# A change to a kernel

A Trainium2 kernel in raw Bass. Each change is traced through the code before it is run; then its result is given, and at the end why.

## The inputs

From the reference program:

~~~python
D_MODEL = 1024
BATCH = 1
SEQ = 512
DEPTH = 2
DEC_BATCH = 1
DEC_SEQ = 32
PAST_LEN = 512
CHUNK = 64
Q_BLOCK = 128
HEAD_DIM = 64
FOX_HEADS = 8
DIFF_HEADS = 4
RWKV_HEADS = 8
FOX_W = FOX_HEADS * HEAD_DIM
DIFF_W = DIFF_HEADS * 2 * HEAD_DIM
RWKV_W = RWKV_HEADS * HEAD_DIM
BRANCH_W = 512
N_BRANCH = 3
DECAY_LORA = 64
AAA_LORA = 64
GATE_LORA = 128
RWKV_IN = 3 * RWKV_W + DECAY_LORA + AAA_LORA + GATE_LORA
ROT_DIM = HEAD_DIM // 4
ROPE_THETA = 500000.0
N_MEM = 256
XATTN_HEADS = 4
XATTN_HEAD_DIM = 128
XATTN_W = XATTN_HEADS * XATTN_HEAD_DIM
FFN_HIDDEN = -(-8 * D_MODEL // (3 * 256)) * 256
IN_SPLITS = (FOX_W, FOX_W, FOX_W, FOX_HEADS, DIFF_W, DIFF_W, DIFF_W, RWKV_IN, N_BRANCH * D_MODEL)
IN_WIDTH = sum(IN_SPLITS)
RWKV_SPLITS = (RWKV_W, RWKV_W, RWKV_W, DECAY_LORA, AAA_LORA, GATE_LORA)
FORGET_BIAS_MEAN = 2.0
RMS_EPS = 1e-6
RWKV_GN_EPS = 64e-5
kernel_name = 'hybrid_fox_diff_rwkv7_stream_step'
~~~

The reference program's inputs, by name, type and shape:

~~~text
x_prompt: float32 [1, 512, 1024]
x_sample: float32 [1, 32, 1024]
mem_prompt: float32 [1, 256, 1024]
cache_fox_k: float32 [2, 1, 512, 8, 64]
cache_fox_v: float32 [2, 1, 512, 8, 64]
cache_fox_logf: float32 [2, 1, 512, 8]
cache_diff_k: float32 [2, 1, 512, 4, 2, 64]
cache_diff_v: float32 [2, 1, 512, 4, 128]
state_rwkv: float32 [2, 1, 8, 64, 64]
state_rwkv_shift: float32 [2, 1, 1792]
cache_mem_k: float32 [2, 1, 256, 4, 128]
cache_mem_v: float32 [2, 1, 256, 4, 128]
norm_mix_pre: float32 [2, 1024]
norm_mix_post: float32 [2, 1024]
w_in: float32 [2, 1024, 7944]
fox_forget_bias: float32 [2, 8]
diff_lambda: float32 [2, 4, 64]
diff_subln: float32 [2, 128]
rwkv_mu: float32 [2, 1792]
rwkv_w0: float32 [2, 512]
rwkv_w2: float32 [2, 64, 512]
rwkv_a0: float32 [2, 512]
rwkv_a2: float32 [2, 64, 512]
rwkv_g2: float32 [2, 128, 512]
rwkv_kk_scale: float32 [2, 512]
rwkv_ka: float32 [2, 512]
rwkv_rk: float32 [2, 8, 64]
rwkv_ln_gain: float32 [2, 512]
rwkv_ln_bias: float32 [2, 512]
w_branch: float32 [2, 3, 512, 1024]
w_out: float32 [2, 1024, 1024]
norm_x_pre: float32 [2, 1024]
norm_x_post: float32 [2, 1024]
norm_mem: float32 [2, 1024]
w_xq: float32 [2, 1024, 512]
w_xkv: float32 [2, 1024, 1024]
w_xo: float32 [2, 512, 1024]
norm_ffn_pre: float32 [2, 1024]
norm_ffn_post: float32 [2, 1024]
w_ffn_in: float32 [2, 1024, 5632]
w_ffn_out: float32 [2, 2816, 1024]
~~~

## The kernel

This version passes the check below. Parts that the changes do not touch are left out, as marked.

~~~python
from contextlib import ExitStack
import math
import numpy as np
import concourse.bass as bass
from concourse import mybir
F32 = mybir.dt.float32
BF16 = mybir.dt.bfloat16
F32R = mybir.dt.float32r
ACT = mybir.ActivationFunctionType
ALU = mybir.AluOpType
AX = mybir.AxisListType
ds = bass.ds
D_MODEL, SEQ, DEPTH, DEC_SEQ, PAST = 1024, 512, 2, 32, 512
CHUNK, HEAD_DIM, FOX_HEADS, DIFF_HEADS, RWKV_HEADS = 64, 64, 8, 4, 8
# ... lines 15 to 19 left out
P = 128
T = SEQ + DEC_SEQ
HT = T // 2
# ... lines 23 to 35 left out
FORGET_AT = 2
# ... lines 37 to 58 left out
R_FQ, R_FK, R_FV, R_DQ, R_DK, R_DV = (i * 512 for i in range(6))
# ... lines 60 to 72 left out
for _name, _w in (("norm_mix_pre", 8), ("norm_mix_post", 8), ("norm_x_pre", 8), ("norm_x_post", 8), ("norm_mem", 8),
                  ("norm_ffn_pre", 8), ("norm_ffn_post", 8), ("rwkv_mu", 14), ("rwkv_w0", 4), ("rwkv_a0", 4),
                  ("rwkv_kk_scale", 4), ("rwkv_ka", 4), ("rwkv_rk", 4), ("rwkv_ln_gain", 4), ("rwkv_ln_bias", 4),
                  ("diff_subln", 1), ("state_rwkv_shift", 14)):
# ... lines 77 to 85 stand in the diff
GROUP = 32
DIFF_TILES = (4, 0, 1, 2, 3)
RW_LOADS = 10
def constants():
# ... lines 90 to 93 left out
    put("ident", np.eye(P))
# ... lines 95 to 106 left out
    same = r // 16 == s // 16
# ... lines 108 to 123 left out
def build_program(nc, A, C_const, C_rope, O):
    (y_prompt, y_sample, p_fox_k, p_fox_v, p_fox_logf, p_diff_k, p_diff_v, p_state, p_shift, p_mem_k, p_mem_v,
# ... lines 126 to 132 stand in the diff
        def twins(name, shape):
# ... lines 134 to 139 stand in the diff
        hT, hTR = twins("hT", [P, KM, T])
        ring = sb("ring", [P, RING, 8, P])
        WHI = sb("WHI", [P, 2, 8, P], F32R)
        WLO = sb("WLO", [P, 2, 8, P], F32R)
        brT, brTR = twins("brT", [P, 12, T])
        CB = sb("CB", [P, NCONST])
        identb = sb("identb", [P, P], BF16)
        mfoxb = sb("mfoxb", [P, P], BF16)
# ... lines 148 to 152 left out
        lam4 = sb("lam4", [P, 4, HEAD_DIM])
        lamp = sb("lamp", [P, 2, HEAD_DIM])
        VR = sb("VR", [P, P])
        PLF = sb("PLF", [P, 4, 8])
# ... lines 157 to 163 stand in the diff
        def vec(name, i):
            return VT[:, _v[name] + i:_v[name] + i + 1]
        def bank_on(b):
            return PS[:, b:min(b + 2, 8), :].rearrange("p a n -> p (a n)")
# ... lines 168 to 175 left out
        def carver(start=0):
            at = [start]
            def carve(*dims, of=U):
# ... lines 179 to 185 stand in the diff
                return v.rearrange(f"p ({names}) -> p {names}", **{"abc"[i]: d for i, d in enumerate(dims)})
            return carve
        cv = carver(0)
        SQ, RS = cv(KM, T), cv(T)
        xtok = cv(5, D_MODEL)
        FOX_BUF = 2 * T + 2 * (T + PAST) + 2 * T + 2 * (4 + 9 + 5) * HEAD_DIM
        cv = carver(FOX_BUF)
        EST = cv(4, T)
        AF = cv(T)
# ... lines 195 to 214 stand in the diff
        ESTL = carver(NU - KM * T - 4 * HT)(4, HT)
        XHI, XLO = brTR[:, 0:KM, :], carver(max(PAST_IN, 2 * FOX_BUF))(KM, T, of=UR)
        RSI = carver(max(PAST_IN, 2 * FOX_BUF) + KM * T)(T)
        FG = carver(max(PAST_IN, 2 * FOX_BUF) + KM * T + T)(T)
        cv = carver(0)
        ROPE = cv(2, T)
        DTMP, DST = cv(T), cv(3, 8)
# ... lines 222 to 231 left out
        cv = carver(FOX_BUF + 2 * T + PAST + T + (4 + 9 + 5) * P)
# ... lines 233 to 239 left out
        LO = carver(3 * TP + 5 * TP + 9 * 4 * CHUNK + 36 * CHUNK * 2 + 18 * CHUNK)(12, T)
        cv = carver(0)
# ... lines 242 to 244 left out
        BE, KH = cv(9, CHUNK), cv(9, CHUNK)
# ... lines 246 to 260 left out
        cv = carver(KM * T + T)
        YT, YL = cv(KM, T), carver(KM * T + T)(KM, T, of=UR)
# ... lines 263 to 270 left out
        cv = carver(KM * T + T)
        MKV = cv(2, 2 * 512)
        CKT, CVT = cv(2, 512), cv(2, 512)
# ... lines 274 to 280 left out
        cv = carver(0)
        GH, GL = cv(KF, T, of=UR), cv(KF, T, of=UR)
        cv = carver(2 * KF * T)
# ... lines 284 to 289 left out
        cv = carver(KM * T + T)
# ... lines 291 to 302 left out
        est_stored, est_free = [sem(f"est_stored{i}") for i in range(4)], sem("est_free")
# ... lines 304 to 307 left out
        lf_step, lf_turned, lf_put, lf_stored, dc_ready = (
            sem(n) for n in ("lf_step", "lf_turned", "lf_put", "lf_stored", "dc_ready"))
        plf_loaded = sem("plf_loaded")
        fx_loaded = [[sem(f"fx_loaded{b}{h}") for h in range(2)] for b in range(2)]
        fx_stored = [sem("fx_stored0"), sem("fx_stored1")]
        fx_scaled, fx_scores, fx_max, fx_exp, fx_norm, fx_turned, fx_put, fx_out, fx_evac = (
# ... lines 314 to 327 left out
        rw_mm, rw_ev, rw_eva = ([sem(f"rw_{n}{g}") for g in range(3)] for n in ("mm", "ev", "eva"))
# ... lines 329 to 333 left out
        fx_rows, shift_stored, lo_w_loaded = (
            sem(n) for n in ("fx_rows", "shift_stored", "lo_w_loaded"))
# ... lines 336 to 353 left out
        def _(sp):
# ... lines 355 to 362 left out
            for l in range(DEPTH):
                n = [0]
                def unit(name, row, kn, col, use, width=P, branch=None):
                    pos = n[0] % RING
                    n[0] += 1
                    sp.wait_ge(*last_use[pos])
                    last_use[pos] = use
                    if branch is not None:
                        src = A[name][ds(l, 1), branch:branch + 1].rearrange("l i (k p) n -> p (l i k) n", p=P)
                    else:
                        src = A[name][ds(l, 1)].rearrange("l (k p) n -> p (l k) n", p=P)
                    sp.dma_start(ring[:, pos, 0:kn, 0:width],
                                 src[:, row:row + kn, col:col + width]).then_inc(slot_loaded[pos], 16)
                load = sp.dma_start
                def after_phase(k):
                    sp.wait_ge(bar, (l * NBAR + k + 1) * 4)
                def branch_loads():
                    def fox_loads(it):
                        g = l * 4 + it
# ... lines 382 to 402 stand in the diff
                        rows = lambda r: proj_d[ds(it * 256 + (r + P * h), P), :]
                        n = 8 + 2 * it + h
                        for i in range(2):
                            sp.wait_ge(late_stored[2 * n % 4 + i], 16 * (l * (N_LATE // 2) + n // 2 + 1))
                        sp.wait_ge(df_free[h], g + 1)
                        load(DQ[h], rows(R_DQ)).then_inc(s, 16)
                        load(DK[h][:, 0:T], rows(R_DK)).then_inc(s, 16)
                        load(DVR[h], rows(R_DV)).then_inc(s, 16)
                        load(DPK[h], A["cache_diff_k"][ds(l, 1), :, :, ds(it * 2 + h, 1), :, :]
# ... lines 412 to 417 left out
                    for it in range(FOX_HEADS // 2):
                        if it < 3:
                            fox_loads(it + 1)
                        else:
                            for h in range(2):
                                sp.wait_ge(fx_free[h], l * 4 + 5)
# ... lines 424 to 533 left out
        def _(pe):
# ... lines 535 to 649 left out
            for l in range(DEPTH):
# ... lines 651 to 674 left out
                for v in range(FORGET_AT + 1, N_IN):
# ... lines 676 to 685 left out
                    if v == FORGET_AT + 3:
# ... lines 687 to 689 left out
                        tr(PS[0:DEC_SEQ, 7, 32:40], AF[0:8, SEQ:T], ident[0:8, 0:8]).then_inc(lf_turned, 1)
                def late(s):
                    n, h, k0 = s // 4, s % 4 // 2, s % 2 * 4
                    v = V_LATE + n
                    if k0 == 0:
                        if h == 0:
                            pe.wait_ge(split_done, l * SPLITS + v + 2)
                        pe.wait_ge(late_evac, l * 2 * N_LATE + 2 * n + h + 1)
                    for k in range(k0, k0 + 4):
                        xhi, xlo = of_h_split(k)
                        whi, wlo = (w[:, v % 2, k, :] for w in (WHI, WLO))
                        for i, (w, x) in enumerate(((whi, xhi), (whi, xlo), (wlo, xhi))):
                            ins = mm(PS[:, 7, 0:HT], w, half(x, h), start=(k == 0 and i == 0), stop=(k == 7 and i == 2))
                    if k0 == 4:
                        ins.then_inc(late_done, 1)
                pe.wait_ge(lf_put, l + 1)
                late(0)
                pe.wait_ge(tile_freed_act, l * TILES + G_IN + N_IN + 4)
                pe.wait_ge(tile_freed_dve, l * TILES + G_IN + N_IN + 4)
                for it in range(FOX_HEADS // 2):
# ... lines 710 to 803 stand in the diff
                        s0 = 4 * 12 + 14 * (2 * it + h)
                        if (it, h) == (0, 0):
                            late(s0)
                        pe.wait_ge(df_loaded[h], (g + 1) * 16 * 5)
                        for i, src in enumerate((DQ[h], DK[h])):
# ... lines 809 to 819 left out
                            if i == 0 and (it, h) == (0, 0):
                                late(s0 + 1)
                                pe.wait_ge(fx_evac, l * 8 + 10)
# ... lines 823 to 945 left out
                for it in range(RWKV_HEADS // 4):
                    for p in range(2):
# ... lines 948 to 977 left out
                        def stage(s, gr):
# ... lines 979 to 989 left out
                            B, K, A, AR = (lambda c: BE[:, ch(c), :], lambda c: KH[:, ch(c), :],
# ... lines 991 to 1210 left out
        def _(act):
            def f(out, in_, func, **kw):
                return act.activation(out, in_, func, **kw)
            def copy(out, in_):
                return act.copy(out, in_)
# ... lines 1216 to 1264 left out
            for l in range(DEPTH):
# ... lines 1266 to 1278 left out
                for v, j in enumerate(IN_ORDER):
# ... lines 1280 to 1291 left out
                    else:
                        act.wait_ge(est_free, l * 12 + e + 1)
# ... lines 1294 to 1300 left out
                    if v == FORGET_AT + 4:
                        act.wait_ge(lf_turned, 2 * l + 2)
                        copy(LFT[:, 0:4, :].rearrange("p a b -> p (a b)"), PS[:, 7, 0:32])
                        copy(LFT[0:DEC_SEQ, 4, :], PS[0:DEC_SEQ, 7, 32:40])
                        act.drain().then_inc(lf_put, 1)
                def late_put(q):
                    act.wait_ge(late_free, l * 2 * N_LATE + q + 1)
                    act.wait_ge(late_done, l * 2 * N_LATE + q + 1)
                    copy(ESTL[:, q % 4, :], PS[:, 7, 0:HT]).then_inc(late_evac, 1)
                for it in range(FOX_HEADS // 2):
# ... lines 1311 to 1333 stand in the diff
                        i = FOX_TILES[k][1]
                        b = next_job()
# ... lines 1336 to 1353 stand in the diff
                        act.wait_ge(df_turned, g * 18 + 9 * h + 1)
                        copy(DVT[h][:, 0:4, :].rearrange("p a b -> p (a b)"), PS[:, 4, :]).then_inc(df_put, 1)
                        act.wait_ge(df_turned, g * 18 + 9 * h + 2)
                        copy(DK[h][:, T:T + PAST], PS[:, 5, :]).then_inc(df_put, 1)
                        q0 = 24 + 7 * (2 * it + h)
                        late_put(q0)
# ... lines 1360 to 1366 left out
                        for k in range(7):
                            if k < 5:
                                i = DIFF_TILES[k]
                                m, n = (P, (i + 1) * P) if i < 4 else (DEC_SEQ, T)
                                for c in range(2):
                                    act.wait_ge(df_max, g * 20 + 10 * h + 2 * k + c + 1)
                                    f(DPB[0:m, k % 3, c, 0:n], diff_scores(k, c)[0:m, 0:n], ACT.Exp,
                                      bias=DST[0:m, k % 3, c:c + 1], accum_out=DST[0:m, k % 3, 2 + c:3 + c])
# ... lines 1375 to 1420 left out
                for p in range(4):
                    for i in range(3):
                        j = 3 * p + i
                        act.wait_ge(lo_done, l * 12 + j + 1)
                        for s in range(2):
                            src, to = PS[:, 2 * (j % 3) + s, 0:HT], half(LO[:, 4 * i + p, :], s)
# ... lines 1427 to 1608 left out
        def _(dve):
# ... lines 1610 to 1723 left out
            ident = const("ident")
# ... lines 1725 to 1732 left out
            for l in range(DEPTH):
# ... lines 1734 to 1752 left out
                for v, j in enumerate(IN_ORDER):
# ... lines 1754 to 1764 left out
                    dve.wait_ge(est_free, l * 12 + e + 1)
# ... lines 1766 to 1775 left out
                    e += 1
# ... lines 1777 to 1784 stand in the diff
                        dve.wait_ge(plf_loaded, (l + 1) * 48)
                        tt(lamp[:, :, :], lam4[:, 0:4:2, :], lam4[:, 1:4:2, :], ALU.mult)
                        dve.drain()
                        dve.tensor_reduce(small[:, 12:14], lamp[:, :, :], AX.X, ALU.add)
# ... lines 1789 to 1791 left out
                        tt(small[:, 16:17], small[:, 15:16], small[:, 14:15], ALU.subtract)
# ... lines 1793 to 1800 left out
                    if v == FORGET_AT + 2:
                        dve.wait_ge(lf_turned, 2 * l + 1)
                        copy(LFX[0:8, T:T + PAST], PS[0:8, 6, :])
                        copy(LFX[0:8, 0:T], AF[0:8, :])
                        dve.drain()
                        dve.tensor_tensor_scan(DC[0:8, 0:SEQ], ones_row[:, 0:SEQ], LFX[0:8, 0:SEQ], 0.0, ALU.mult, ALU.add)
                    if v == FORGET_AT + 3:
                        dve.tensor_tensor_scan(DC[0:8, T:T + PAST], ones_row[:, 0:PAST], LFX[0:8, T:T + PAST], 0.0,
                                               ALU.mult, ALU.add)
                        dve.drain()
# ... lines 1811 to 1817 stand in the diff
                    split_unit(l, V_LATE + n + 2)
# ... lines 1819 to 1864 stand in the diff
                    for h in range(2):
                        for i, x in enumerate((DQ[h], DK[h])):
# ... lines 1867 to 2287 left out
        def _(pool):
            dma = pool.dma_start
            def wait(sem_, value):
                pool.wait_ge(sem_, value)
# ... lines 2292 to 2295 left out
            for l in range(DEPTH):
                for name, row in _v.items():
                    a = A[name][ds(l, 1)]
                    n = NVEC_OF[name]
                    if name == "rwkv_rk":
                        src = a.rearrange("l (r h) d -> (l r) (h d)", r=4)
                    elif name == "state_rwkv_shift":
                        src = a.rearrange("l b (r c) -> (l b r) c", c=P)
                    else:
                        src = a.rearrange("l (r c) -> (l r) c", c=P)
# ... lines 2306 to 2313 left out
                wait(vec_loaded, (l + 1) * 16 * 17)
                wait(plf_loaded, (l + 1) * 48)
                phase_end(pool, l, 0)
                def est_kept(e):
                    wait(est_stored[e % 4], 16 * (l * 3 + e // 4 + 1))
                    pool.sem_inc(est_free, 1)
                e = 0
                for v, j in enumerate(IN_ORDER):
                    if j is None:
                        continue
                    wait(tile_freed_act, l * TILES + G_IN + v + 5)
                    wait(tile_freed_dve, l * TILES + G_IN + v + 5)
                    dma(proj_d[j * P:(j + 1) * P, :], EST[:, e % 4, :]).then_inc(est_stored[e % 4], 16)
# ... lines 2327 to 2336 stand in the diff
                        dma(s_fox_logf[ds(l, 1)].rearrange("l b t h -> (l b t) h"), LFT[0:DEC_SEQ, 4, :]) \
                            .then_inc(lf_stored, 16)
                for e in (10, 11):
                    est_kept(e)
                def late_kept(q):
                    wait(late_stored[q % 4], 16 * (l * (N_LATE // 2) + q // 4 + 1))
                    pool.sem_inc(late_free, 1)
                def late_store(q):
                    wait(late_evac, l * 2 * N_LATE + q + 2)
                    r, h = (12 + LATE_ORDER[q // 2]) * P, q % 2
                    dma(proj_d[r:r + P, h * HT:(h + 1) * HT], ESTL[:, q % 4, :]).then_inc(late_stored[q % 4], 16)
                    if q >= 2:
# ... lines 2349 to 2366 stand in the diff
                    for h in range(2):
                        q0 = 24 + 7 * (2 * it + h)
                        late_store(q0)
                        wait(df_put, g * 18 + 9 * h + 4)
                        dma(p_diff_v[ds(l, 1), :, :, ds(it * 2 + h, 1), :]
                            .rearrange("l b (t p) h d -> p (l b t h) d", p=P), DVT[h][:, 0:4, :]) \
                            .then_inc(df_stored[h], 16)
                        dma(s_diff_v[ds(l, 1), :, :, ds(it * 2 + h, 1), :].rearrange("l b t h d -> (l b t h) d"),
                            DVT[h][0:DEC_SEQ, 4, :]).then_inc(df_stored[h], 16)
# ... lines 2376 to 2383 left out
                        wait(df_evac, g * 2 + h + 2)
                        wait(df_stored[h], (g + 1) * 64)
# ... lines 2386 to 2446 left out
            for b in range(5):
                pool.wait_ge(end_put, b + 1)
                to = y_prompt[0, b * P:(b + 1) * P, 0:512] if b < 4 else y_sample[0, :, 0:512]
# ... lines 2450 to 2463 left out
def kernel(**inputs):
# ... lines 2465 to 2475 left out
    for name, a in zip(("const", "rope"), constants()):
        arrays[f"in_{name}_dram"] = a
        tables.append(nc.dram_tensor(f"in_{name}_dram", a.shape, _mybir.dt.from_np(a.dtype), kind="ExternalInput").ap())
    outs = [nc.dram_tensor(f"out_{i}_dram", shape, _mybir.dt.float32, kind="ExternalOutput").ap()
            for i, shape in enumerate(_OUTS)]
# ... lines 2481 to 2483 left out
~~~

## The check

Each version is built for the chip and then run in the instruction-level simulator with its race detector on. The run must end, and the outputs must be finite and agree with the reference within bounds. A version can fail by a data race, a semaphore race, a deadlock, NaN or inf, wrong values, a read of memory that it has not written, or a refusal by the build. The simulator fills memory that was never written with NaN and refuses most reads of bytes that still belong to an earlier tile.

## Change 1, to the kernel above

~~~diff
--- before.py
+++ after.py
@@ -77,9 +77,14 @@
     _v[_name], NVEC_OF[_name] = _n, _w
     _n += _w
 NVEC = _n
-FOX_TILES = ((0, 0), (1, 0), (0, 4), (0, 1), (1, 1), (1, 4), (0, 2), (1, 2), (0, 3), (1, 3))
-FOX_SLOT = (0, 1, 4, 2, 3, 5, 0, 1, 2, 3)
-FOX_VALUES = {4: (0, 1), 7: (3, 4), 8: (2, 5), 10: (6, 7), 12: (8, 9)}
+FOX_TILES = ((0, 0), (1, 0), (None, 4), (0, 1), (1, 1), (0, 2), (1, 2), (0, 3), (1, 3))
+N_FT = len(FOX_TILES)
+FOX_BANK = (0, 1, 2, 0, 1, 2, 3, 0, 1)
+FOX_SLOT = (0, 1, 4, 2, 3, 0, 1, 2, 3)
+FOX_FIRST = 4
+FOX_JOBS = FOX_FIRST + N_FT
+PIECES = 3
+PIECES_IN = 9
 X_TILES = ((None, 4),) + tuple((h, i) for h in range(4) for i in range(4))
 N_XT = len(X_TILES)
 N_XTURN = 8 + N_XT
@@ -126,7 +131,7 @@
      s_fox_k, s_fox_v, s_fox_logf, s_diff_k, s_diff_v, s_state, s_shift) = O
     proj_d = nc.dram_tensor("proj_scratch", (R_END, T), F32).ap()
     gate_d = nc.dram_tensor("gate_scratch", (3 * D_MODEL, T), F32).ap()
-    dcum_d = nc.dram_tensor("dcum_scratch", (2, FOX_HEADS, T + PAST), F32).ap()
+    dcum_d = nc.dram_tensor("dcum_scratch", (PIECES, FOX_HEADS, T + PAST), BF16).ap()
     with ExitStack() as ctx:
         def sb(name, shape, dt=F32):
             return ctx.enter_context(nc.sbuf_tensor(name, shape, dt))
@@ -134,6 +139,8 @@
             at = -(-nc.sbuf_base // 32) * 32
             t = sb(name, shape)
             return t, nc.alloc_sbuf_tensor_at(name + "_r", shape, F32R, offset=at)
+        def short_twin(name, at, n):
+            return nc.alloc_sbuf_tensor_at(name + "_s", [P, n], BF16, offset=at)
         def sem(name):
             return ctx.enter_context(nc.semaphore(name))
         xT = sb("xT", [P, KM, T])
@@ -157,7 +164,9 @@
         WF = sb("WF", [P, KM, GROUP])
         GSEL = sb("GSEL", [P, 8])
         NU = 26000
+        U_AT = -(-nc.sbuf_base // 32) * 32
         U, UR = twins("U", [P, NU])
+        US = short_twin("U", U_AT, 2 * NU)
         PS = ctx.enter_context(nc.psum_tensor("PS", [P, 8, 512], F32))
         def const(name):
             return CB[:, _c[name][0]:_c[name][1]]
@@ -179,7 +188,7 @@
                 n = int(np.prod(dims))
                 v = of[:, at[0]:at[0] + n]
                 at[0] += n
-                assert at[0] <= NU, at[0]
+                assert at[0] <= (2 * NU if of is US else NU), at[0]
                 if len(dims) == 1:
                     return v
                 names = " ".join("abc"[:len(dims)])
@@ -195,20 +204,26 @@
         DC = cv(T + PAST)
         LFT = cv(5, 8)
         LFX = cv(T + PAST)
-        NDC = cv(T + PAST)
+        PIECES_AT = FOX_BUF + 5 * T + T + PAST + 40 + T + PAST
+        DCP = carver(2 * PIECES_AT)(PIECES, T + PAST, of=US)
+        cv(T + PAST)
         TZ = cv(2, T)
         ONES = cv(SEQ)
         PAST_IN = FOX_BUF + 5 * T + 3 * (T + PAST) + 40 + 2 * T + SEQ
         HH = carver(NU - KM * T)(KM, T, of=UR)
         cv = carver(0)
-        FQ, FK, FVR, FPK, FVT, FKT = ([], [], [], [], [], [])
-        for _ in range(2):
-            FQ.append(cv(2, T))
-            FK.append(cv(2, T + PAST))
-            FVR.append(cv(2, T))
-            FPK.append(cv(2, 4, HEAD_DIM))
-            FVT.append(cv(2, 9, HEAD_DIM))
-            FKT.append(cv(2, 5, HEAD_DIM))
+        FQ, FK, FVR, FPK, FVT, FKT, FDQ, FDK = ([], [], [], [], [], [], [], [])
+        for b in range(2):
+            cv = carver(b * FOX_BUF)
+            FQ.append(cv(T))
+            FK.append(cv(T + PAST))
+            FVR.append(cv(T))
+            FPK.append(cv(4, P))
+            FVT.append(cv(9, P))
+            FKT.append(cv(5, P))
+            cv = carver(2 * (b * FOX_BUF + 3 * T + PAST + (4 + 9 + 5) * P))
+            FDQ.append(cv(T, of=US))
+            FDK.append(cv(T + PAST, of=US))
         cv = carver(max(PAST_IN, 2 * FOX_BUF))
         FP, FPT = cv(3, T), cv(6, 5 * P)
         FST = cv(3, 4)
@@ -382,21 +397,24 @@
                         for r in range(3):
                             e = 3 * it + r
                             sp.wait_ge(est_stored[e % 4], 16 * (l * 3 + e // 4 + 1))
-                        sp.wait_ge(lf_stored, (l + 1) * 64)
+                        sp.wait_ge(lf_stored, (l + 1) * 48)
                         sp.wait_ge(fx_rows, l * 2 + min(it, 1) + 1)
+                        b = it % 2
+                        early, late_s = fx_loaded[b]
+                        rows = lambda r: proj_d[it * P + r:it * P + r + P, :]
+                        hd = lambda name: A[name][ds(l, 1), :, :, it * 2:it * 2 + 2, :] \
+                            .rearrange("l b (t p) h d -> p (l b t) (h d)", p=P)
                         for h in range(2):
-                            b, s = it % 2, fx_loaded[it % 2][h]
-                            rows = lambda r: proj_d[it * P + r + 64 * h:it * P + r + 64 * h + 64, :]
-                            hd = lambda name: A[name][ds(l, 1), :, :, it * 2 + h, :] \
-                                .rearrange("l b (t p) d -> p (l b t) d", p=P)
                             sp.wait_ge(fx_free[h], g + 1)
-                            load(FVR[b][0:64, h, :], rows(R_FV)).then_inc(s, 16)
-                            load(FK[b][0:64, h, 0:T], rows(R_FK)).then_inc(s, 16)
-                            load(FPK[b][:, h, :, :], hd("cache_fox_k")).then_inc(s, 16)
-                            load(FQ[b][0:64, h, :], rows(R_FQ)).then_inc(s, 16)
-                            load(FQ[b][64:65, h, :], dcum_d[0, it * 2 + h:it * 2 + h + 1, 0:T]).then_inc(s, 16)
-                            load(FK[b][65:66, h, :], dcum_d[1, it * 2 + h:it * 2 + h + 1, :]).then_inc(s, 16)
-                            load(FVT[b][:, h, 5:9, :], hd("cache_fox_v")).then_inc(s, 16)
+                        load(FVR[b], rows(R_FV)).then_inc(early, 16)
+                        load(FK[b][:, 0:T], rows(R_FK)).then_inc(early, 16)
+                        load(FQ[b], rows(R_FQ)).then_inc(late_s, 16)
+                        for h in range(2):
+                            r = 64 * h
+                            load(FDQ[b][r:r + PIECES, :], dcum_d[:, it * 2 + h, 0:T]).then_inc(late_s, 16)
+                            load(FDK[b][r + PIECES:r + 2 * PIECES, :], dcum_d[:, it * 2 + h, :]).then_inc(late_s, 16)
+                        load(FPK[b], hd("cache_fox_k")).then_inc(early, 16)
+                        load(FVT[b][:, 5:9, :], hd("cache_fox_v")).then_inc(early, 16)
                     def diff_loads(it, h):
                         g = l * 2 + it
                         s = df_loaded[h]
@@ -710,94 +728,126 @@
                     g = l * 4 + it
                     job = [0]
                     def put_bank():
-                        j = job[0]
+                        j = g * FOX_JOBS + job[0]
                         job[0] += 1
-                        pe.wait_ge(fx_put, g * 16 + j + 1)
+                        pe.wait_ge(fx_put, j + 1)
                         return PS[:, 4 + j % 2, :]
-                    def fox_prologue(h):
-                        pe.wait_ge(fx_loaded[it % 2][h], (l * 2 + it // 2 + 1) * 16 * 7)
+                    rows_of = [slice(64 * h, 64 * h + 64) for h in range(2)]
+                    pieces_of = [slice(64 * h, 64 * h + 2 * PIECES) for h in range(2)]
+                    q_all, k_all, d_q, d_k = FQ[it % 2], FK[it % 2], FDQ[it % 2], FDK[it % 2]
+                    def turned(src, n):
+                        b = put_bank()
+                        for t in range(n):
+                            ins = tr(b[:, t * P:(t + 1) * P], src(t), ident)
+                        ins.then_inc(fx_turned, 1)
+                    def fox_new_rows():
+                        pe.wait_ge(fx_loaded[it % 2][0], (l * 2 + it // 2 + 1) * 16 * 4)
+                        turned(lambda t: FVR[it % 2][:, t * P:(t + 1) * P], 4)
+                        turned(lambda t: k_all[:, t * P:(t + 1) * P], 4)
+                    def fox_past_rows():
+                        turned(lambda t: FPK[it % 2][:, t, :], 4)
+                        b = put_bank()
+                        tr(b[0:DEC_SEQ, 0:P], FVR[it % 2][:, SEQ:T], ident)
+                        tr(b[0:DEC_SEQ, P:2 * P], k_all[:, SEQ:T], ident).then_inc(fx_turned, 1)
+                    def fox_scores(k):
+                        i = FOX_TILES[k][1]
+                        n, q = (i + 1) * P, slice(i * P, (i + 1) * P)
+                        banks = [(FOX_BANK[k + h], rows_of[h], pieces_of[h]) for h in range(2)]
+                        for b, r, d in banks:
+                            mm(PS[:, b, 0:n], q_all[r, q], k_all[r, 0:n], start=True, stop=False)
+                        for b, r, d in banks:
+                            mm(PS[:, b, 0:n], d_q[d, q], d_k[d, 0:n], start=False, stop=False)
+                        for b, r, d in banks:
+                            mm(PS[:, b, n - P:n], identb[:, :], mfoxb[:, :], start=False, stop=True).then_inc(fx_scores, 1)
+                    def fox_sample_scores():
+                        pe.wait_ge(fx_put, g * FOX_JOBS + 2 + 1 + 2)
+                        pe.wait_ge(fx_evac, g * 2 + 2)
+                        outs = [(slice(32 * h, 32 * h + 32), rows_of[h], pieces_of[h]) for h in range(2)]
+                        for o, r, d in outs:
+                            mm(PS[o, 2, :], q_all[r, SEQ:T], k_all[r, T:T + PAST], start=True, stop=False)
+                        for o, r, d in outs:
+                            mm(PS[o, 3, 0:32], q_all[r, SEQ:T], k_all[r, SEQ:T], start=True, stop=False)
+                        for o, r, d in outs:
+                            mm(PS[o, 2, :], d_q[d, SEQ:T], d_k[d, T:T + PAST], start=False, stop=True)
+                        for o, r, d in outs:
+                            mm(PS[o, 3, 0:32], d_q[d, SEQ:T], d_k[d, SEQ:T], start=False, stop=False)
+                        for h, (o, r, d) in enumerate(outs):
+                            m = slice(64 * h, 64 * h + 32)
+                            ins = mm(PS[o, 3, 0:32], identb[m, m], mfoxb[m, m], start=False, stop=True)
+                        ins.then_inc(fx_scores, 1)
+                    def fox_turn(k):
+                        i = FOX_TILES[k][1]
+                        pe.wait_ge(fx_norm, g * N_FT + k + 1)
+                        if i < 4:
+                            turned(lambda t: FP[:, k % 3, t * P:(t + 1) * P], i + 1)
+                            return
                         b = put_bank()
                         for t in range(5):
                             w = P if t < 4 else DEC_SEQ
-                            ins = tr(b[0:w, t * 64:(t + 1) * 64], FVR[it % 2][0:64, h, t * P:t * P + w], ident[0:64, 0:64])
+                            ins = tr(b[0:w, t * 64:(t + 1) * 64], FP[0:64, k % 3, t * P:t * P + w], ident[0:64, 0:64])
                         ins.then_inc(fx_turned, 1)
-                        b = put_bank()
+                    def fox_values(k):
+                        i = FOX_TILES[k][1]
+                        pe.wait_ge(fx_put, g * FOX_JOBS + FOX_FIRST + k + 1 + 1 + 2)
+                        if i == 0:
+                            pe.wait_ge(fx_evac, g * 2 + 2)
+                        for t in range(i + 1):
+                            for h, r in enumerate(rows_of):
+                                ins = mm(PS[r, 6, i * P:(i + 1) * P], FVT[it % 2][:, t, r],
+                                         FPT[:, FOX_SLOT[k + h], t * P:(t + 1) * P], start=(t == 0), stop=(t == i))
+                        if i == 3:
+                            ins.then_inc(fx_out, 1)
+                    def fox_sample_values():
+                        pe.wait_ge(fx_put, g * FOX_JOBS + FOX_FIRST + 2 + 1 + 2)
+                        pe.wait_ge(fx_exp, g * N_FT + 7)
+                        pt = FPT[:, FOX_SLOT[2], :]
                         for t in range(5):
-                            w = P if t < 4 else DEC_SEQ
-                            ins = tr(b[0:w, t * 64:(t + 1) * 64], FK[it % 2][0:64, h, t * P:t * P + w], ident[0:64, 0:64])
-                        ins.then_inc(fx_turned, 1)
-                        b = put_bank()
-                        for t in range(4):
-                            ins = tr(b[0:64, t * P:(t + 1) * P], FPK[it % 2][:, h, t, :], ident)
-                        ins.then_inc(fx_turned, 1)
-                    def fox_scores(k):
-                        h, i = FOX_TILES[k]
-                        if i == 0:
-                            pe.wait_ge(fx_scaled, g * 2 + h + 1)
-                        if k >= 3:
-                            pe.wait_ge(fx_exp, g * 10 + k - 2)
-                        b = k % 3
-                        if i < 4:
-                            n = (i + 1) * P
-                            q = FQ[it % 2][0:66, h, i * P:(i + 1) * P]
-                            mm(PS[:, b, 0:n], q, FK[it % 2][0:66, h, 0:n], start=True, stop=False)
-                            ins = mm(PS[:, b, n - P:n], identb[:, :], mfoxb[:, :], start=False, stop=True)
-                        else:
-                            pe.wait_ge(fx_put, g * 16 + (3, 6)[h] + 2)
-                            pe.wait_ge(fx_evac, g * 2 + 2)
-                            q = FQ[it % 2][0:66, h, SEQ:T]
-                            mm(PS[0:32, b, :], q, FK[it % 2][0:66, h, T:T + PAST], start=True, stop=True)
-                            mm(PS[0:32, b + 1, 0:32], q, FK[it % 2][0:66, h, SEQ:T], start=True, stop=False)
-                            ins = mm(PS[0:32, b + 1, 0:32], identb[0:32, 0:32], mfoxb[0:32, 0:32], start=False,
-                                     stop=True)
-                        ins.then_inc(fx_scores, 1)
-                    def fox_turn(k):
-                        h, i = FOX_TILES[k]
-                        pe.wait_ge(fx_norm, g * 10 + k + 1)
-                        b = put_bank()
-                        if i < 4:
-                            for t in range(i + 1):
-                                ins = tr(b[:, t * P:(t + 1) * P], FP[:, k % 3, t * P:(t + 1) * P], ident)
-                        else:
-                            for t in range(5):
-                                w = P if t < 4 else DEC_SEQ
-                                ins = tr(b[0:w, t * 32:(t + 1) * 32], FP[0:32, k % 3, t * P:t * P + w],
-                                         ident[0:32, 0:32])
-                        ins.then_inc(fx_turned, 1)
-                    def fox_values(tiles):
-                        pe.wait_ge(fx_put, g * 16 + 6 + tiles[1] + 1 + 2)
-                        if tiles == (0, 1):
-                            pe.wait_ge(fx_evac, g * 2 + 2)
-                        i = FOX_TILES[tiles[0]][1]
-                        heads = [(h, slice(64 * h, 64 * h + 64), FPT[:, FOX_SLOT[k], :]) for h, k in enumerate(tiles)]
-                        if i < 4:
-                            for t in range(i + 1):
-                                for h, o, pt in heads:
-                                    ins = mm(PS[o, 6, i * P:(i + 1) * P], FVT[it % 2][:, h, t, :], pt[:, t * P:(t + 1) * P],
-                                             start=(t == 0), stop=(t == i))
-                        else:
-                            for t in range(4):
-                                for h, o, pt in heads:
-                                    mm(PS[o, 3, 64:96], FVT[it % 2][:, h, 5 + t, :], pt[:, t * 32:(t + 1) * 32],
-                                       start=(t == 0), stop=False)
-                            for h, o, pt in heads:
-                                ins = mm(PS[o, 3, 64:96], FVT[it % 2][0:32, h, 4, :], pt[0:32, 128:160], start=False,
-                                         stop=True)
-                        if tiles == (8, 9):
-                            ins.then_inc(fx_out, 1)
-                    for k in range(13):
-                        if k < 2:
-                            fox_prologue(k)
-                        if k < 10:
-                            fox_scores(k)
-                        if k in (10, 11):
-                            fox_turn(k - 2)
-                        if k < (12 if it else 11):
-                            late(12 * it + k + (0 if it else 1))
-                        if 2 <= k <= 9:
-                            fox_turn(k - 2)
-                        if k in FOX_VALUES:
-                            fox_values(FOX_VALUES[k])
+                            w, v = (P, 5 + t) if t < 4 else (DEC_SEQ, 4)
+                            for h, r in enumerate(rows_of):
+                                mm(PS[r, 3, 480:512], FVT[it % 2][0:w, v, r], pt[0:w, t * 64 + 32 * h:t * 64 + 32 * h + 32],
+                                   start=(t == 0), stop=(t == 4))
+                    def slice_of(m):
+                        late(12 * it + m - 1)
+                    fox_new_rows()
+                    pe.wait_ge(fx_scaled, g + 1)
+                    if it:
+                        pe.wait_ge(fx_exp, g * N_FT)
+                    fox_scores(0)
+                    if it:
+                        slice_of(1)
+                    fox_past_rows()
+                    slice_of(2)
+                    fox_sample_scores()
+                    fox_turn(0)
+                    slice_of(3)
+                    fox_turn(1)
+                    slice_of(4)
+                    pe.wait_ge(fx_exp, g * N_FT + 2)
+                    fox_scores(3)
+                    fox_values(0)
+                    fox_turn(2)
+                    slice_of(5)
+                    pe.wait_ge(fx_exp, g * N_FT + 3)
+                    fox_scores(5)
+                    slice_of(6)
+                    fox_turn(3)
+                    fox_turn(4)
+                    pe.wait_ge(fx_exp, g * N_FT + 5)
+                    fox_scores(7)
+                    slice_of(7)
+                    fox_turn(5)
+                    fox_values(3)
+                    slice_of(8)
+                    fox_turn(6)
+                    fox_sample_values()
+                    slice_of(9)
+                    fox_turn(7)
+                    slice_of(10)
+                    fox_turn(8)
+                    fox_values(5)
+                    slice_of(11)
+                    fox_values(7)
+                    slice_of(12)
                 for it in range(DIFF_HEADS // 2):
                     g = l * 2 + it
                     for h in range(2):
@@ -1311,23 +1361,25 @@
                     g = l * 4 + it
                     job = [0]
                     def next_job():
-                        j = job[0]
+                        j = g * FOX_JOBS + job[0]
                         job[0] += 1
-                        act.wait_ge(fx_turned, g * 16 + j + 1)
+                        act.wait_ge(fx_turned, j + 1)
                         return PS[:, 4 + j % 2, :]
-                    def fox_prologue(h):
-                        for to in (FVT, FKT):
-                            b = next_job()
-                            copy(to[it % 2][:, h, 0:4, :].rearrange("p a b -> p (a b)"), b[:, 0:256])
-                            copy(to[it % 2][0:DEC_SEQ, h, 4, :], b[0:DEC_SEQ, 256:320])
-                            act.drain().then_inc(fx_put, 1)
+                    def fox_new_put(to):
                         b = next_job()
-                        copy(FK[it % 2][0:64, h, T:T + PAST], b[0:64, :]).then_inc(fx_put, 1)
+                        copy(to[it % 2][:, 0:4, :].rearrange("p a b -> p (a b)"), b).then_inc(fx_put, 1)
+                    def fox_past_put():
+                        b = next_job()
+                        copy(FK[it % 2][:, T:T + PAST], b).then_inc(fx_put, 1)
+                        b = next_job()
+                        copy(FVT[it % 2][0:DEC_SEQ, 4, :], b[0:DEC_SEQ, 0:P])
+                        copy(FKT[it % 2][0:DEC_SEQ, 4, :], b[0:DEC_SEQ, P:2 * P])
+                        act.drain().then_inc(fx_put, 1)
                     def fox_exp(k):
                         i = FOX_TILES[k][1]
-                        act.wait_ge(fx_max, g * 10 + k + 1)
-                        m, n = (P, (i + 1) * P) if i < 4 else (DEC_SEQ, T)
-                        f(FP[0:m, k % 3, 0:n], bank_on(k % 3)[0:m, 0:n], ACT.Exp, bias=FST[0:m, k % 3, 0:1],
+                        act.wait_ge(fx_max, g * N_FT + k + 1)
+                        m, n = (P, (i + 1) * P) if i < 4 else (2 * DEC_SEQ, T)
+                        f(FP[0:m, k % 3, 0:n], bank_on(FOX_BANK[k])[0:m, 0:n], ACT.Exp, bias=FST[0:m, k % 3, 0:1],
                           accum_out=FST[0:m, k % 3, 1:2])
                         act.drain().then_inc(fx_exp, 1)
                     def fox_put(k):
@@ -1336,18 +1388,36 @@
                         if i < 4:
                             copy(FPT[:, FOX_SLOT[k], 0:(i + 1) * P], b[:, 0:(i + 1) * P]).then_inc(fx_put, 1)
                         else:
-                            copy(FPT[:, FOX_SLOT[k], 0:P], b[:, 0:P])
-                            copy(FPT[0:32, FOX_SLOT[k], P:P + 32], b[0:32, P:P + 32])
+                            copy(FPT[:, FOX_SLOT[k], 0:256], b[:, 0:256])
+                            copy(FPT[0:DEC_SEQ, FOX_SLOT[k], 256:320], b[0:DEC_SEQ, 256:320])
                             act.drain().then_inc(fx_put, 1)
-                    for k in range(12):
-                        if k < 2:
-                            fox_prologue(k)
-                        if k < 10:
-                            fox_exp(k)
-                        if k % 2 == (1 if it else 0):
-                            late_put(6 * it + k // 2)
-                        if k >= 2:
-                            fox_put(k - 2)
+                    fox_new_put(FVT)
+                    fox_new_put(FKT)
+                    fox_exp(0)
+                    fox_exp(1)
+                    fox_past_put()
+                    late_put(6 * it)
+                    fox_put(0)
+                    fox_exp(2)
+                    fox_put(1)
+                    late_put(6 * it + 1)
+                    fox_exp(3)
+                    fox_exp(4)
+                    fox_put(2)
+                    fox_exp(5)
+                    late_put(6 * it + 2)
+                    fox_put(3)
+                    fox_put(4)
+                    fox_exp(6)
+                    fox_exp(7)
+                    fox_put(5)
+                    fox_exp(8)
+                    late_put(6 * it + 3)
+                    fox_put(6)
+                    fox_put(7)
+                    late_put(6 * it + 4)
+                    fox_put(8)
+                    late_put(6 * it + 5)
                 for it in range(DIFF_HEADS // 2):
                     g = l * 2 + it
                     for h in range(2):
@@ -1777,8 +1847,8 @@
                     if v == 1:
                         split_unit(l, 4)
                     if v == 3:
-                        dve.memset(FQ[0][64:66, :, :], 1.0)
-                        dve.memset(FK[0][64:66, :, :], 1.0)
+                        dve.memset(FDQ[0], -1.0)
+                        dve.memset(FDK[0], 1.0)
                         dve.memset(ONES, 1.0)
                         dve.drain().then_inc(fx_rows, 1)
                     if v == 8:
@@ -1811,7 +1881,17 @@
                         dve.tensor_tensor_scan(DC[0:8, SEQ:T], ones_row[:, 0:DEC_SEQ], LFX[0:8, SEQ:T],
                                                DC[0:8, T + PAST - 1:T + PAST], ALU.mult, ALU.add)
                         dve.drain()
-                        ts(NDC[0:8, :], DC[0:8, :], -1.0, None, ALU.mult)
+                    if v == PIECES_IN:
+                        rest = LFX[0:8, :]
+                        copy(DCP[0:8, 0, :], DC[0:8, :])
+                        dve.drain()
+                        tt(rest, DC[0:8, :], DCP[0:8, 0, :], ALU.subtract)
+                        dve.drain()
+                        copy(DCP[0:8, 1, :], rest)
+                        dve.drain()
+                        tt(rest, rest, DCP[0:8, 1, :], ALU.subtract)
+                        dve.drain()
+                        copy(DCP[0:8, 2, :], rest)
                         dve.drain().then_inc(dc_ready, 1)
                 def late_split(n):
                     dve.wait_ge(late_done, l * 2 * N_LATE + 2 * n + 2)
@@ -1819,46 +1899,59 @@
                 for it in range(FOX_HEADS // 2):
                     g = l * 4 + it
                     def fox_max(k):
-                        h, i = FOX_TILES[k]
-                        m, n = (P, (i + 1) * P) if i < 4 else (DEC_SEQ, T)
-                        dve.wait_ge(fx_scores, g * 10 + k + 1)
-                        dve.tensor_reduce(FST[0:m, k % 3, 0:1], bank_on(k % 3)[0:m, 0:n], AX.X, ALU.max,
+                        i = FOX_TILES[k][1]
+                        m, n = (P, (i + 1) * P) if i < 4 else (2 * DEC_SEQ, T)
+                        dve.wait_ge(fx_scores, g * N_FT + k + 1)
+                        dve.tensor_reduce(FST[0:m, k % 3, 0:1], bank_on(FOX_BANK[k])[0:m, 0:n], AX.X, ALU.max,
                                           negate=True).then_inc(fx_max, 1)
                     def fox_norm(k):
-                        h, i = FOX_TILES[k]
-                        m, n = (P, (i + 1) * P) if i < 4 else (DEC_SEQ, T)
-                        dve.wait_ge(fx_exp, g * 10 + k + 1)
+                        i = FOX_TILES[k][1]
+                        m, n = (P, (i + 1) * P) if i < 4 else (2 * DEC_SEQ, T)
+                        dve.wait_ge(fx_exp, g * N_FT + k + 1)
                         dve.reciprocal(FST[0:m, k % 3, 2:3], FST[0:m, k % 3, 1:2])
                         dve.drain()
                         ts(FP[0:m, k % 3, 0:n], FP[0:m, k % 3, 0:n], FST[0:m, k % 3, 2:3], None, ALU.mult) \
                             .then_inc(fx_norm, 1)
-                    def fox_scale(h):
-                        dve.wait_ge(fx_loaded[it % 2][h], (l * 2 + it // 2 + 1) * 16 * 7)
-                        ts(FQ[it % 2][0:64, h, :], FQ[it % 2][0:64, h, :], HEAD_DIM ** -0.5, None, ALU.mult).then_inc(fx_scaled, 1)
+                    def fox_scale(it):
+                        dve.wait_ge(fx_loaded[it % 2][1], (l * 2 + it // 2 + 1) * 16 * 5)
+                        ts(FQ[it % 2], FQ[it % 2], HEAD_DIM ** -0.5, None, ALU.mult).then_inc(fx_scaled, 1)
                     def fox_evac():
                         dve.wait_ge(fx_out, g + 1)
                         copy(brT[:, it, 0:SEQ], PS[:, 6, :])
-                        copy(brT[:, it, SEQ:T], PS[:, 3, 64:96])
+                        copy(brT[:, it, SEQ:T], PS[:, 3, 480:512])
                         dve.drain().then_inc(fx_evac, 2)
-                    for k in range(11):
-                        if k < 2:
-                            fox_scale(k)
-                        if k < 10:
-                            fox_max(k)
-                        if k >= 1:
-                            fox_norm(k - 1)
-                        if k in (3, 8):
-                            late_split(3 * it + k // 8)
-                        if (it, k) == (0, 2):
-                            dve.wait_ge(est_free, l * 12 + 16)
-                            dve.wait_ge(lf_stored, (l + 1) * 64)
-                            dve.memset(FQ[1][64:66, :, :], 1.0)
-                        if it == 0 and k in (4, 5):
-                            dve.memset(FK[1][64:66, k - 4, :], 1.0)
-                        if (it, k) == (0, 5):
-                            dve.drain().then_inc(fx_rows, 1)
+                    if it == 0:
+                        fox_scale(0)
+                    fox_max(0)
+                    fox_max(1)
+                    fox_norm(0)
+                    fox_norm(1)
+                    fox_max(2)
+                    fox_norm(2)
+                    if it == 0:
+                        dve.wait_ge(est_free, l * 12 + 16)
+                        dve.wait_ge(lf_stored, (l + 1) * 48)
+                        dve.memset(FDQ[1], -1.0)
+                        dve.memset(FDK[1], 1.0)
+                        dve.drain().then_inc(fx_rows, 1)
+                    fox_max(3)
+                    fox_max(4)
+                    fox_norm(3)
+                    fox_norm(4)
+                    late_split(3 * it)
+                    fox_max(5)
+                    fox_max(6)
+                    fox_norm(5)
+                    fox_max(7)
+                    fox_norm(6)
+                    fox_max(8)
+                    fox_norm(7)
+                    fox_norm(8)
+                    late_split(3 * it + 1)
+                    if it < 3:
+                        fox_scale(it + 1)
+                    fox_evac()
                     late_split(3 * it + 2)
-                    fox_evac()
                 dve.wait_ge(rope_loaded, 16 * (l + 1))
                 for it in range(DIFF_HEADS // 2):
                     g = l * 2 + it
@@ -2327,10 +2420,9 @@
                     if e >= 2:
                         est_kept(e - 2)
                     e += 1
-                    if v == FORGET_AT + 5:
+                    if v == PIECES_IN + 1:
                         wait(dc_ready, l + 1)
-                        dma(dcum_d[0], DC[0:8, :]).then_inc(lf_stored, 16)
-                        dma(dcum_d[1], NDC[0:8, :]).then_inc(lf_stored, 16)
+                        dma(dcum_d.rearrange("i h t -> h i t"), DCP[0:8, :, :]).then_inc(lf_stored, 16)
                         wait(lf_put, l + 1)
                         dma(p_fox_logf[ds(l, 1)].rearrange("l b (t p) h -> p (l b t) h", p=P), LFT[:, 0:4, :]) \
                             .then_inc(lf_stored, 16)
@@ -2349,18 +2441,17 @@
                         late_kept(q - 2)
                 for it in range(FOX_HEADS // 2):
                     g = l * 4 + it
-                    for h in range(2):
-                        wait(fx_put, g * 16 + (3, 6)[h] + 2)
-                        for t, op, os_ in ((FVT, p_fox_v, s_fox_v), (FKT, p_fox_k, s_fox_k)):
-                            dma(op[ds(l, 1), :, :, it * 2 + h, :].rearrange("l b (t p) d -> p (l b t) d", p=P),
-                                t[it % 2][:, h, 0:4, :]).then_inc(fx_stored[h], 16)
-                            dma(os_[ds(l, 1), :, :, it * 2 + h, :].rearrange("l b t d -> (l b t) d"),
-                                t[it % 2][0:DEC_SEQ, h, 4, :]).then_inc(fx_stored[h], 16)
-                        for q in ((0, 1), (2, 3, 4, 5))[h]:
-                            late_store(6 * it + q)
+                    wait(fx_put, g * FOX_JOBS + FOX_FIRST + 2)
+                    for i, (t, op, os_) in enumerate(((FVT, p_fox_v, s_fox_v), (FKT, p_fox_k, s_fox_k))):
+                        dma(op[ds(l, 1), :, :, it * 2:it * 2 + 2, :].rearrange("l b (t p) h d -> p (l b t) (h d)", p=P),
+                            t[it % 2][:, 0:4, :]).then_inc(fx_stored[i], 16)
+                        dma(os_[ds(l, 1), :, :, it * 2:it * 2 + 2, :].rearrange("l b t h d -> (l b t) (h d)"),
+                            t[it % 2][0:DEC_SEQ, 4, :]).then_inc(fx_stored[i], 16)
+                    for q in range(6):
+                        late_store(6 * it + q)
                     for h in range(2):
                         wait(fx_evac, g * 2 + h + 3)
-                        wait(fx_stored[h], (g + 1) * 64)
+                        wait(fx_stored[h], (g + 1) * 32)
                         pool.sem_inc(fx_free[h], 1)
                 for it in range(DIFF_HEADS // 2):
                     g = l * 2 + it
~~~

### Trace

1. Inventory, in diff order.
 - Constants: 9 `FOX_TILES`, `FOX_BANK`, `FOX_SLOT`, 13 jobs, 3 pieces.
 - `dcum_d` becomes BF16 with 3 pieces; `US` is a BF16 alias of `U`.
 - Carving: `DCP` replaces `NDC`; FOX buffers hold both heads on 128 partitions, plus `FDQ`/`FDK`.
 - SP: 5 + 4 loads per `it`, `lf_stored` at 48.
 - PE: two heads side by side, one stacked sample tile, unrolled schedule.
 - ACT: matching puts and exps.
 - DVE: memsets of `FDQ`/`FDK`, pieces at `v == PIECES_IN`, unrolled schedule, `fox_scale` one `it` ahead.
 - Pool: one `dcum` store, 4 K/V stores per `it`, `fx_stored` at 32.

2. Space. `FOX_BUF` = 1088+2112+1088+2304 = 6592 words. The new buffer is 544+1056+544+512+1152+640 = 4448, equal to `3*T + PAST + 18*P`. `FDQ` takes 272 words and `FDK` 528, ending at 5248, inside 6592. `PIECES_AT` = 6592+2720+1056+40+1056 = 11464, which is where `NDC` stood.

3. Does `DCP` fit its reservation? It takes 3*1056 BF16 = 1584 words, 11464 to 13048, but `cv(T + PAST)` reserves 1056, so it covers the first 528 words of `TZ` (from 12520). `ONES` starts at 13608 and is untouched. `TZ` users are in left-out lines. The name sits with the forget buffers, and DVE reaches v=9 after waiting on `lf_turned` at v=4. The printed lines show no later use of `TZ`, so nothing fails here.

4. Buffer 1 against older tenants. `FDQ[1]` is 11040..11312 and `FDK[1]` 11312..11840, over `LFX` and `DCP`. The memsets follow `dve.wait_ge(lf_stored, (l + 1) * 48)`, which is three DMAs (dcum, prompt logf, sample logf), so `DCP` has been read. `LFX` belongs to DVE by then. SP loads buffer 1 only after `fx_rows` reaches l*2+2. `FVT[1]` (9248..10400) over `LFT` is covered by the same waits.

5. Buffer 0. `dve.memset(FDQ[0], -1.0)` and `dve.memset(FDK[0], 1.0)` at v=3 write words 4448..5248, over `RS` (4352..4896) and the head of `xtok`. `RS` readers are in left-out lines. `RSI` is a separate buffer in the live region, and the old load of `FPK[0]` also covered `RS` in this phase, though later. An open spot, with no printed reader after v=3.

6. Bias arithmetic. `FDQ` rows r..r+2 are D pieces, the next three -1. `FDK` rows r..r+2 are 1, the next three the pieces. K=6 gives D_q - D_k, the same as the old two rows. The pieces: cast, drain, subtract, drain, cast, drain, subtract, drain, cast. Each dependent pair has a drain; three BF16 pieces carry about 24 bits. Loads `[3,544]` and `[3,1056]` match `dcum_d`, and the store view `h i t` matches `DCP[0:8]`. No cast occurs in any DMA.

7. Load counts. Early: `FVR`, `FK`, `FPK`, `FVT` = 4*16; PE waits 16*4. Late: `FQ` plus 4 = 5; DVE waits 16*5. PE reaches `FDQ` only after `fx_scaled >= g+1`, behind DVE's late wait. A reload of the same buffer needs `fx_free`, so no partial count can be mistaken.

8. Jobs. The old values wait implies `fx_put` starts at 2. Global j = g*13+job; the waits j+1 mean job j-2 was copied, and both engines use `4 + j % 2`, so odd 13 does no harm. PE turns run 0,1,...,8 in order and ACT puts likewise. `fox_values(7)` waits g*13+15, all 13 puts, so banks 4 and 5 are free for the diff phase.

9. Score banks. Increments per g: 2+1+2+2+2 = 9. `fox_scores(3)` waits exp +2 (banks 0,1), `fox_scores(5)` +3 (sample left 2,3), `fox_scores(7)` +5. The next `it` waits g*9. Sample values write `PS[r, 3, 480:512]` after exp +7, so tile 6 in bank 3 is consumed; the next sample scores wait `fx_evac` g*2+2. DVE and ACT meet no shared bank: max(1) on bank 1 beside exp(0) on 0, max(6) on 3 beside exp(5) on 2.

10. Sample tile: do two row tiles collide in bank 2? Head 0 uses rows 0..63 and writes partitions 0..31; head 1 uses rows 64..127 and writes 32..63. The Trainium skill's PSUM page reports the measured TensorE collision for one bank × quadrant and makes `has_written` per quadrant. Each quadrant here is written from one half of the rows, and its `start=True` clears only its own. The mask blocks `identb[m, m]` and `mfoxb[m, m]` share start partitions. DVE and ACT read `[0:64, 0:544]` from bank 2, exactly what was written. The same page also quotes AWS's broader wording against different row tiles in one bank, which leaves a small doubt.

11. Values. Turned sample blocks are 64 wide; `t*64 + 32*h` picks head h; `FVT` index 5+t for the past and 4 for the new 32 tokens matches the column order of the scores. Prompt values are [64,128] per head into separate halves of bank 6.

12. Slot reuse. exp(3..8) each come after put(k-3) on ACT, so `FP[k % 3]` has been turned. put(5) and put(6) reuse slots 0,1 after turn(5), which PE issues after values(0); put(7) follows turn(7), after values(3). The page on TensorE states matmuls finish in program order. max(7) comes after norm(5) and max(8) after norm(6), so `FST` is safe, reciprocal and drain included.

13. Deadlock by hand, first `it`. PE scores(0), past rows, slice 2; ACT exp 0,1, past put, late_put(0). Slice 3 needs late_put(0): met. Slice 5 needs late_put(1), after exp(2) and put(1): PE issued sample scores and turn(1). Slice 7 needs late_put(2), after exp(5): scores(5) is issued. Slice 9 needs late_put(3), after put(5), exp(8). Slice 11 needs late_put(4), after put(7): turn(7) is before slice 10. `late_split(3*it)` needs slices 1..4, issued before scores(5). The last trip ends with slice 12 and late_put(5), then the diff phase's `late(48)`.

14. Early scale. `fox_scale(it + 1)` before `fox_evac()` needs load it+1, which needs `fx_free` from g-1 only; no cycle. Its buffer is not read by the current `it`. Pool frees after `fx_stored` 32*(g+1), two DMAs for each of V and K, and `fx_evac`. Pool at v=10 waits for `dc_ready` from v=9, ahead of it.

15. Weighing. Counts, banks, slots and layouts close. The riskiest new access is the memset of `FDK[1]` over `DCP`, closed by the `lf_stored` wait at 48. `RS` at v=3, `TZ`, and any hidden old count of `lf_stored` remain unseen. The forecast is a pass.

Verdict before the run: it passes the check (chance of passing: 80 in 100).

### Result

The version passed the check. It also gave the right result on a Trainium2 chip.

## Why change 1 passed

A near version failed with a data race:

~~~text
PsumBankConflict: PSUM bank conflict (core 0): PE WRITE(PS) and the earlier PE WRITE(PS) both use PSUM bank 3, partitions 32-63, and nothing orders them: the earlier instruction is PE instruction #714 and engine PE is only synchronized with PE instructions through #692. PSUM collision: two Tensor Engine matmuls from different row tiles (stationary operands at SBUF partitions 64 and 0, tiling mode 32x32) write the same PSUM bank quadrant (partitions 32-63 and 32-63) without ordering. The PE array runs different row tiles of one tiling mode concurrently; on trn2 this is NRT error 1004 (PSUM_COLLISION) at 4 or more fp32 columns per matmul and silently wrong sums at 1-2 columns.
[cut]
~~~

From that version to this one:

~~~diff
--- before.py
+++ after.py
@@ -772,6 +772,7 @@
                         for o, r, d in outs:
                             mm(PS[o, 3, 0:32], d_q[d, SEQ:T], d_k[d, SEQ:T], start=False, stop=False)
-                        for o, r, d in outs:
-                            ins = mm(PS[o, 3, 0:32], identb[0:32, 0:32], mfoxb[0:32, 0:32], start=False, stop=True)
+                        for h, (o, r, d) in enumerate(outs):
+                            m = slice(64 * h, 64 * h + 32)
+                            ins = mm(PS[o, 3, 0:32], identb[m, m], mfoxb[m, m], start=False, stop=True)
                         ins.then_inc(fx_scores, 1)
                     def fox_turn(k):
~~~

The riskiest place is the stacked sample tile. Head 1 writes `PS[32:64, 3, 0:32]` with stationary operands starting at SBUF partition 64: `q_all[r, SEQ:T]` with K=64, then `d_q[d, SEQ:T]` with K=6. `m = slice(64 * h, 64 * h + 32)` makes its mask matmul use rows 64 to 95, so all three writes to that quadrant start at row 64. Head 0 keeps to rows from 0 and partitions 0 to 31.

The near version used `identb[0:32, 0:32]` for both heads. Its head 1 mask therefore came from row tile 0. The message gives bank 3, partitions 32-63, stationary operands at 64 and 0, and mode 32x32. The pair is likely the K=6 bias matmul and that mask. No wait stands between them.

The deciding rule comes from the message and the Trainium skill's PSUM page: different row tiles of one tiling mode must not write one bank × quadrant unordered. The page gives error 1004 or silently wrong sums. No chip run of the near version is shown.

In the kernel before the change each head's sample tile was separate, and both its bias-carrying query and its mask started at row 0.

The buffer sums, 13 jobs and 9 score increments per `it` also recount correctly.

The trace in hindsight. The forecast was right. Step 10 decided it: it named row tiles and saw that "Each quadrant here is written from one half of the rows", through `identb[m, m]`. Its doubt about AWS's wider bank wording is settled for this pattern by the correct chip result. Step 14 rests on the unprinted starting value of `fx_free`: with a start of 1, `fox_scale(it + 1)` before `fox_evac()` would deadlock, so the finished run implies a higher start. Step 8 infers the start of `fx_put` likewise. Steps 3 and 5 leave `TZ` and `RS` to unprinted readers; the simulator pass shows no checked conflict there.

To carry over. When two heads' small matmuls are stacked into different partition quadrants of one PSUM bank, check that all matmuls of one tiling mode in an accumulation group, masks and biases included, start at the same SBUF row tile for their quadrant, or that a wait or an explicit drain orders them.
